# A change to a kernel

A Trainium2 kernel in Tile. Each change is traced through the code before it is run; then its result is given, and at the end why.

## The inputs

From the reference program:

~~~python
D_MODEL = 1024
BATCH = 1
SEQ = 256
DEPTH = 2
N_MEM = 256
D_FF = 2816
EPS = 1e-6
GLA_HEADS = 4
GLA_DK = D_MODEL // 2 // GLA_HEADS
GLA_DV = D_MODEL // GLA_HEADS
GLA_GATE_RANK = 16
GLA_GATE_TAU = 16.0
GLA_CHUNK = 64
MLA_HEADS = 8
MLA_Q_RANK = 384
MLA_KV_RANK = 256
MLA_NOPE = 128
MLA_ROPE = 64
MLA_DV = 128
ROPE_BASE = 10000.0
Q_BLOCK = 128
MEM_HEADS = 4
MEM_DH = 128
MEM_Q_WIDTH = MEM_HEADS * MEM_DH
MIX_WIDTH = D_MODEL + MEM_Q_WIDTH
GLA_WIDTHS = (GLA_HEADS * GLA_DK, GLA_HEADS * GLA_DK, GLA_HEADS * GLA_DV,
              GLA_GATE_RANK, GLA_HEADS * GLA_DV, MEM_Q_WIDTH)
GLA_IN = sum(GLA_WIDTHS)
GLA_SPLITS = tuple(int(c) for c in np.cumsum(GLA_WIDTHS)[:-1])
MLA_WIDTHS = (MLA_Q_RANK, MLA_KV_RANK, MLA_ROPE, MEM_Q_WIDTH)
MLA_IN = sum(MLA_WIDTHS)
MLA_SPLITS = tuple(int(c) for c in np.cumsum(MLA_WIDTHS)[:-1])
N_GLA = (DEPTH + 1) // 2
N_MLA = DEPTH // 2
DEPTH_2 = 1
D_MIX = D_MODEL
D_LRU = D_MIX // 2
LRU_HEADS = 8
CONV_WIDTH = 4
LRU_C = 8.0
def setup_inputs(seed=0):
    out = dict(first_inputs(seed))
    for name, value in second_inputs(seed + 1).items():
        if name != "x":
            out[name + "_2"] = value
    return out
def setup_inputs(seed=0):
    import zlib
    import numpy as np
    out = dict(_drawn_inputs(seed))
    spreads = {}
    factors = {'ffn1_norm': 3.083,
     'ffn2_norm': 3.936,
     'mem_norm': 7.709,
     'memq_norm': 8.0,
     'memk_norm': 8.0,
     'gla_out_norm': 4.093,
     'mla_q_norm': 8.0,
     'mla_kv_norm': 8.0,
     'mla_qn_norm': 8.0,
     'mla_qr_norm': 8.0,
     'mla_kn_norm': 8.0,
     'mla_kr_norm': 8.0,
     'norm1_g_2': 4.01,
     'conv_b_2': 3.542,
     'lru_ba_f_2': 29.041,
     'lru_bx_f_2': 27.014,
     'lru_ba_b_2': 33.028,
     'lru_bx_b_2': 21.443,
     'norm2_g_2': 4.974,
     'normf_g_2': 22.856}
    for name, (base, spread) in spreads.items():
        noise = np.random.default_rng([zlib.crc32(name.encode()), seed]).standard_normal(out[name].shape)
        drawn = base * np.exp(spread * noise) if base else spread * noise
        out[name] = __import__('jax').numpy.asarray(drawn.astype(out[name].dtype))
    for name, factor in factors.items():
        out[name] = (out[name] * factor).astype(out[name].dtype)
    return out
~~~

## The kernel

This version passes the check below. Parts that the changes do not touch are left out, as marked.

~~~python
from collections import deque
from contextlib import ExitStack
import numpy as np
import concourse.bass as bass
import concourse.tile as tile
from concourse import mybir
F32 = mybir.dt.float32
F32R = mybir.dt.float32r
I32 = mybir.dt.int32
AF = mybir.ActivationFunctionType
OP = mybir.AluOpType
AX = mybir.AxisListType
P = 128
S = 256
D = 1024
KD = 8
# ... lines 17 to 64 left out
def _pack(I):
    A = {}
    A["xT"] = np.ascontiguousarray(I["x"][0].reshape(S, KD, P).transpose(2, 1, 0))
    A["memT"] = np.ascontiguousarray(I["mem"][0].reshape(S, KD, P).transpose(2, 1, 0))
# ... lines 69 to 77 left out
    A["g_qk"] = np.ascontiguousarray(
        _ws(g[:, :1024]).reshape(4, 2, P, KD, P).transpose(0, 2, 1, 3, 4)).reshape(4, P, 2048)
    A["g_v"] = _rows2(g[:, 1024:2048])
    low = np.zeros((P, KD, P), np.float32)
    low[:, :, :16] = g[:, 2048:2064].reshape(KD, P, 16).transpose(1, 0, 2)
    A["g_low"] = low.reshape(1, P, 1024)
    A["g_r"] = np.ascontiguousarray(
        _ws(g[:, 2064:3088]).reshape(4, 2, P, KD, P).transpose(0, 2, 1, 3, 4)).reshape(4, P, 2048)
# ... lines 86 to 95 left out
    A["w_in2"] = np.ascontiguousarray(
        _ws(I["w_in_2"]).reshape(6, 2, P, KD, P).transpose(0, 2, 1, 3, 4)).reshape(6, P, 2048)
# ... lines 98 to 106 left out
    A["e_gate"] = np.ascontiguousarray(I["w_gate_2"]).reshape(NE, KD, P, 2048)
    A["e_up"] = np.ascontiguousarray(I["w_up_2"]).reshape(NE, KD, P, 2048)
# ... lines 109 to 129 left out
    cst[:, o:o + w] = I["w_router_2"].reshape(KD, P, NE).transpose(1, 0, 2).reshape(P, P)
# ... lines 131 to 155 left out
        self.slot = None
# ... lines 157 to 164 left out
class Step:
    def __init__(self, act, dve, f, pe=0.0, need=(), key=None, lat=0.0, da=False, free=False):
        self.act, self.dve, self.f, self.pe, self.key, self.lat, self.da, self.free = act, dve, f, pe, key, lat, da, free
        self.need = (need,) if isinstance(need, str) else need
class Build:
# ... lines 170 to 177 left out
    def task(self, fn, pieces=(), units=(), **k):
        self.tasks.append(Task(fn, pieces, units, **k))
    def stream(self, *steps):
        self.streams.append([max(self.t_act, self.t_dve), deque(steps)])
    def mark(self, key):
        self.done[key] = max(self.t_act, self.t_dve)
    def account(self, act, dve, pe=0.0, ready=0.0, da=False, lat=0.0):
# ... lines 185 to 188 left out
        for eng, c in ((("t_dve", dve / 2), ("t_act", act), ("t_dve", dve / 2)) if da else (("t_act", act), ("t_dve", dve))):
# ... lines 190 to 193 left out
        return t + lat
# ... lines 195 to 198 left out
    def emit_step(self, st):
        x = st[1].popleft()
        st[0] = self.account(x.act, x.dve, x.pe, self.ready(st[0], x), x.da, x.lat)
        x.f()
        if x.key:
            self.done[x.key] = st[0]
    def ready(self, t, x):
        return max([0.0 if x.free else t] + [self.done[k] for k in x.need])
    def drip(self):
        go = True
        while go:
            go = False
            for st in self.streams:
# ... lines 212 to 215 left out
                t = self.t_pe if x.pe else self.t_dve if x.da or not x.act else self.t_act
# ... lines 217 to 224 left out
    def ensure(self, *keys):
        for key in keys:
            if key in self.done:
                continue
            for st in self.streams:
                if any(x.key == key for x in st[1]):
                    while key not in self.done:
                        self.ensure(*st[1][0].need)
                        self.emit_step(st)
                    break
            else:
                raise AssertionError(key)
    def flush(self):
        for st in self.streams:
            while st[1]:
                self.ensure(*st[1][0].need)
# ... lines 241 to 260 left out
    def split(self, p, free):
        nc = self.nc
        assert p.unit.tile is not None
        raw = p.unit.tile[:, p.off:p.off + p.w]
        t = self.split_p.tile([P, 2, 1024], F32R, name="ws", tag="ws", bufs=SPLIT_BUFS)
        p.H, p.L = t[:, 0, :p.w], t[:, 1, :p.w]
        nc.scalar.copy(p.H, raw)
        nc.vector.tensor_tensor(p.L, raw, p.H.bitcast(F32), op=OP.subtract)
# ... lines 269 to 311 left out
    def ws_task(self, pieces, fn, cur):
        def go():
            ps = self.ps().rearrange("p (a t) -> p a t", a=2)
            n = len(pieces)
            first = True
            xH, xL = cur["hH"], cur["hL"]
            for k in range(KD):
                for s, p in enumerate(pieces):
                    H = p.H.rearrange("p (k m) -> p k m", k=KD)
                    L = p.L.rearrange("p (k m) -> p k m", k=KD)
                    self.mm3(ps[:, s], H[:, k], L[:, k], xH[:, k], xL[:, k], first, k == KD - 1 and s == n - 1)
                    first = False
                if self.mid and k == self.mid[0][0]:
                    self.mid.popleft()[1]()
            if "bc" in cur:
                fn(ps)
                return
            if "wait" not in cur:
                cur["wait"] = []
                self.mid.append((4, lambda: self.norm_tok(cur)))
                self.mid.append((1, lambda: self.norm_bc(cur)))
            cur["wait"].append(lambda: fn(ps))
        self.task(go, pieces)
        return self.tasks[-1]
    def rows_tasks(self, pieces, kper, width, nblk, banks, cur, fn, at=None):
        st = {}
        nk = len(pieces) * kper
        nw = width // nblk
        for i, p in enumerate(pieces):
            def go(i=i, p=p):
                if i == 0:
                    st["b"] = {(m, n): banks(m, n) for m in range(2) for n in range(nblk)}
                H = p.H.rearrange("p (k n) -> p k n", k=kper)
                L = p.L.rearrange("p (k n) -> p k n", k=kper)
                xH, xL = cur["hH"], cur["hL"]
                for kk in range(kper):
                    k = i * kper + kk
                    for m in range(2):
                        ms = slice(m * P, (m + 1) * P)
                        for n in range(nblk):
# ... lines 352 to 354 left out
                            mm(o, xH[:, k, ms], H[:, kk, ns], start=(k == 0), stop=False)
                            mm(o, xH[:, k, ms], L[:, kk, ns], start=False, stop=False)
                            mm(o, xL[:, k, ms], H[:, kk, ns], start=False, stop=(k == nk - 1))
                if i == len(pieces) - 1:
                    fn(st["b"])
            self.task(go, [p])
# ... lines 361 to 365 left out
    def norm_bank(self, b, gname, hH, hL, st):
        nc, x = self.nc, self.x
        for c in (2 * b, 2 * b + 1):
            g = self.col(gname, c)
            nc.scalar.activation(hH[:, c], x[:, c], AF.Copy, scale=g)
            nc.vector.scalar_tensor_tensor(hL[:, c], x[:, c], g, hH[:, c].bitcast(F32), op0=OP.mult, op1=OP.subtract)
        self.sq_bank(b, st)
    def sq_bank(self, b, st):
        nc, x = self.nc, self.x
        sq = self.h_p.tile([P, 512], F32, name="sq", tag="sq", bufs=2)
# ... lines 376 to 378 left out
        else:
            if b == 1:
                st["acc"] = self.h_p.tile([P, 512], F32, name="sqa", tag="sqa", bufs=1)
# ... lines 382 to 417 left out
        nc.scalar.copy(bc, ps[:, :S])
        return bc
    def x_bank(self, b, y, factor):
        nc = self.nc
        xv = self.x[:, 2 * b:2 * b + 2].rearrange("p a t -> p (a t)")
        if factor == 1.0:
            nc.vector.tensor_tensor(xv, y, xv, op=OP.add)
        else:
            nc.vector.scalar_tensor_tensor(xv, y, factor, xv, op0=OP.mult, op1=OP.add)
    def new_h(self):
        hH = self.h_p.tile([P, KD, S], F32R, name="hH", tag="hH", bufs=1)
        hL = self.h_p.tile([P, KD, S], F32R, name="hL", tag="hL", bufs=1)
        return hH, hL
    def y_start(self):
        self.y = [self.ps(f"y{b}") for b in range(4)]
        self.y_first = True
    def y_chunk(self, p, aH, aL):
        if self.y_first:
            self.y_start()
        for d in range(KD):
            o = self.y[d // 2][:, (d % 2) * S:(d % 2 + 1) * S]
# ... lines 439 to 456 stand in the diff
        gu, dd = self.A[f"gu{w}{i}"], self.A[f"dd{w}{i}"]
        cur = self.cur
        GU = [self.halves(gu[f]) for f in range(NF)]
        DD = [p for j in range(NF // 2) for p in self.halves(dd[j])]
        a = {}
        def up(f):
            def evac(ps):
                t = self.t_p.tile([P, 2, S], F32, name="gu", tag="gu", bufs=3)
                nc.vector.tensor_tensor(t, ps, cur["bc"][:, None, :].to_broadcast([P, 2, S]), op=OP.mult)
                nc.scalar.activation(t[:, 0], t[:, 0], AF.Silu)
                nc.vector.tensor_tensor(t[:, 1], t[:, 0], t[:, 1], op=OP.mult)
                aH = self.t_p.tile([P, S], F32R, name="aH", tag="aH", bufs=5)
                aL = self.t_p.tile([P, S], F32R, name="aL", tag="aL", bufs=5)
                nc.scalar.copy(aH, t[:, 1])
                nc.vector.tensor_tensor(aL, t[:, 1], aH.bitcast(F32), op=OP.subtract)
                a[f] = (aH, aL)
                self.charge(0.6, 1.3)
            self.ws_task(GU[f], evac, cur)
        def down(f):
            self.task(lambda: self.y_chunk(DD[f], *a.pop(f)), [DD[f]])
        lag = 3
# ... lines 478 to 486 left out
    def tail(self, ch, factor, nxt):
        st = {}
        def go():
            if nxt is not None:
                st["hH"], st["hL"] = self.new_h()
            self.y_tail([(p, *f()) for p, f in ch], factor,
                        (lambda b: self.norm_bank(b, nxt, st["hH"], st["hL"], st)) if nxt is not None else (lambda b: None))
        self.task(go, [p for p, _ in ch])
        self.cur = st
# ... lines 496 to 511 left out
        mx = self.sm_p.tile([P, 8], F32, name="mx", tag="mx", bufs=4)
# ... lines 513 to 540 left out
    def mem_begin(self, i):
        nc = self.nc
        st = self.mem = {}
        mu = Unit(self.A["memT"].rearrange("p k t -> p (k t)"))
        def load():
            raw = mu.tile.rearrange("p (k t) -> p k t", k=KD)
            H = self.mem_p.tile([P, KD, S], F32R, name="mH", tag="mH", bufs=1)
            L = self.mem_p.tile([P, KD, S], F32R, name="mL", tag="mL", bufs=1)
            st["hH"], st["hL"] = H, L
            if i == 0:
                sq = self.t_p.tile([P, 2, 1024], F32, name="msq", tag="msq", bufs=1)
            def chunk(c):
                g = self.col(f"mem_norm{i}", c)
                nc.scalar.activation(H[:, c], raw[:, c], AF.Copy, scale=g)
                nc.vector.scalar_tensor_tensor(L[:, c], raw[:, c], g, H[:, c].bitcast(F32), op0=OP.mult, op1=OP.subtract)
# ... lines 556 to 563 left out
            steps = [Step(0.4, 0.4, lambda c=c: chunk(c), free=True) for c in range(KD)]
            if i == 0:
                steps += [Step(1.0, 0, lambda b=b: square(b)) for b in range(2)] + [Step(0, 0, add, lat=4), Step(0, 0.1, sums, 1.7)]
            self.stream(*steps, Step(0, 0, lambda: self.release(mu)))
        self.task(load, units=[mu], hold=True)
    def mem_kv(self, i, tk, tv, before, done, at=None):
        nc = self.nc
        pieces = [p for j in range(4) for p in self.halves(self.A[f"kv{i}"][j])]
        def evac(b):
            before()
            if tk == tv:
                t = self.h_p.tile([P, 2, 2, 512], F32, name="mkv", tag=tk, bufs=1)
# ... lines 576 to 586 left out
    def heads_T(self, rows, nh, gain, name, tag, owner, pool=None, need=(), T=None):
        nc = self.nc
        box = {}
        def pair(h0):
# ... lines 591 to 598 left out
            for h in (0, 1):
                for m in range(2):
                    nc.tensor.transpose(ps[:, h, m * P:(m + 1) * P], rows(m, h0 + h), self.ident)
# ... lines 602 to 636 left out
    def gla(self, nxt):
        nc, A = self.nc, self.A
        i, cur = 0, self.cur
# ... lines 640 to 650 left out
        self.task(begin)
# ... lines 652 to 667 left out
        self.ws_task(self.halves(A["g_qk"][0]), qk(0), cur)
        self.ws_task(self.halves(A["g_low"][0]), low, cur)
        for j in range(1, 4):
            self.ws_task(self.halves(A["g_qk"][j]), qk(j), cur)
# ... lines 672 to 710 left out
        def gates():
            lam_begin, lam_steps = self.log_lam()
            self.stream(
                Step(0.6, 0.6, lambda: z(0), 0.9, "low"),
                Step(0.6, 0.6, lambda: z(1), 0.9, free=True),
                Step(2.3, 0, lambda: (nc.scalar.activation(g["ab"], g["ab"], AF.Exp, scale=-1.0), lam_begin()), key="lam"),
# ... lines 717 to 719 left out
                Step(0, 1.1, diff, key="diff", lat=1.2))
            self.stream(
# ... lines 722 to 727 left out
                Step(0, 1.1, lambda: pk("3", nc.vector), key="3"),
                Step(0, 1.1, lambda: pq("4"), key="4", free=True))
            lam_steps[0].need = ("lam",)
            self.stream(*lam_steps)
            k3 = lambda h: Step(0.3, 0.35, lambda: k3s(h), 0.65, ("3", "12") if h == 0 else (), f"k3{h}", free=h > 0)
            self.stream(*[k3(h) for h in range(4)])
        self.task(gates)
        ms = [{} for _ in range(4)]
        ss = {}
        def v_done(b):
# ... lines 738 to 745 left out
            o = lambda h: Step(0.7, 0.6, lambda: outs(h), 1.4, ("4", f"st{h}"), key=f"out{h}", free=True)
            self.stream(sts(0), sts(1), o(0), sts(2), o(1), sts(3), o(2), o(3))
        self.rows_tasks([p for j in range(4) for p in self.halves(A["g_v"][j])], 1, 1024, 2,
                        lambda m, n: self.ps(f"y{2 * m + n}"), cur, v_done)
        def qm_done(b):
            self.ensure("12", "4")
# ... lines 752 to 759 left out
        def r_evac(j):
            def evac(ps):
                if j % 2 == 0:
                    self.ensure("k33")
# ... lines 764 to 767 left out
                if j == 3:
                    self.stream(
                        Step(2.3, 0, lambda: silu(0), lat=2.5),
                        Step(1.0, 0, lambda: silu(1), key="r", lat=3, free=True))
                    self.stream(Step(1.5, 0.2, o_root, 0, ("out0", "out1", "out2", "out3", "r"), key="oroot", lat=5))
            return evac
        for j in range(4):
            self.ws_task(self.halves(A["g_r"][j]), r_evac(j), cur)
        def kv_done():
            v = lambda m: self.mk[:, m].rearrange("p (h d) -> p h d", h=4)
            self.stream(*[Step(0.5, 0.6, lambda m=m: self.row_sums(v(m), 4, P, ss["k"][:, 4 * m:4 * m + 4]), key=f"ks{m}", free=m > 0) for m in range(2)])
            self.mem_heads(ss["k"], i, "gq")
            S = lambda h, need=(): Step(0.9, 1.4, lambda: self.mem_s(h, ms[h]), 0.9, need, f"s{h}", da=True, free=h > 0)
            X = lambda h: Step(0.55, 0, lambda: self.mem_x(h, ms[h]), 0.45, f"s{h}", f"x{h}", free=True)
            O = lambda h: Step(0.3, 0.35, lambda: self.mem_o(h, ms[h]), 0.9, f"x{h}", f"o{h}", free=True)
            self.stream(
                S(0, ("mkT2", "qmT2")), S(1), X(0), S(2), X(1), O(0), S(3), X(2), O(1), X(3), O(2), O(3))
        self.mem_kv(i, "gbc", "mv", lambda: self.ensure("out3", "qmT2"), kv_done,
                    {6: lambda: self.task(lambda: (oT(0), oT(1)))})
# ... lines 787 to 834 left out
        WO = [p for j in range(6) for p in self.halves(A[f"wo{i}"][j])]
# ... lines 836 to 841 left out
        def oT(h):
            self.ensure("oroot")
# ... lines 844 to 850 left out
            H, L = g["hl"][:, h % 2, 0], g["hl"][:, h % 2, 1]
            nc.vector.tensor_tensor(t, ps.rearrange("p c m t -> p c (m t)"), g["r", h // 2][:, 2 * (h % 2):2 * (h % 2) + 2], op=OP.mult)
            nc.scalar.copy(H, t)
            nc.vector.tensor_tensor(L, t, H.bitcast(F32), op=OP.subtract)
            for c in range(2):
                g["oT", 2 * h + c] = (H[:, c], L[:, c])
        for c in range(8):
            self.task(lambda c=c: self.y_chunk(WO[c], *g["oT", c]), [WO[c]])
            if c in (1, 3):
                self.task(lambda h=(c + 3) // 2: oT(h))
        def mem_y(h):
            self.ensure(f"o{h}")
            return ms[h]["o"]
        for h in range(2):
            self.task(lambda h=h: self.y_chunk(WO[8 + h], *mem_y(h)), [WO[8 + h]])
        self.tail([(WO[8 + h], lambda h=h: mem_y(h)) for h in (2, 3)], 1.0, nxt)
    def qm_heads(self, qm, ss, i, tq, **k):
        v = lambda m: qm[:, m].rearrange("p (h d) -> p h d", h=4)
        self.stream(*[Step(0.5, 0.6, lambda m=m: self.row_sums(v(m), 4, P, ss[:, 8 + 4 * m:12 + 4 * m]), key=f"qs{m}", free=m > 0) for m in range(2)])
        self.stream(*self.heads_T(lambda m, h: qm[:, m, h * P:(h + 1) * P], 4, f"memq{i}", "qmT", tq, self, **k))
    def mem_heads(self, ss, i, tk, **k):
# ... lines 872 to 878 left out
        self.stream(Step(0.3, 0.3, root, 0, ("ks0", "ks1", "qs0", "qs1"), key="sc", lat=2.2))
        self.stream(*self.heads_T(lambda m, h: self.mk[:, m, h * P:(h + 1) * P], 4, f"memk{i}", "mkT", tk, self, need="sc", **k))
    def mla(self, nxt):
        nc, A = self.nc, self.A
        i, cur = 1, self.cur
# ... lines 884 to 899 left out
        self.task(begin)
# ... lines 901 to 908 left out
        def kq_done(b):
# ... lines 910 to 935 left out
            self.stream(Step(0.3, 0.3, kr_sums), Step(0, 0, kr_rope, 0, "kroots", lat=3), Step(0.3, 0, kr_T, 0.25, key="krT"))
# ... lines 937 to 940 left out
        self.rows_tasks([p for j in range(4) for p in self.halves(A["m_kq"][j], 576)], 1, 576, 2,
                        lambda m, n: self.ps(f"y{2 * m + n}"), cur, kq_done,
                        {2: lambda: self.task(lambda: self.norm_tok(cur)), 4: lambda: self.task(lambda: self.norm_bc(cur))})
# ... lines 944 to 955 left out
        def c_norm(which):
            ps = self.ps()
            c0, c1, w, name = (0, 3, 384, "rq") if which == "q" else (3, 5, 256, "rk")
            for m in range(2):
                for c in range(c0, c1):
                    nc.tensor.matmul(ps[:, m:m + 1], g["csq"][:, c, m * P:(m + 1) * P], self.ones[:, 0:1],
                                     start=(m == 0 and c == c0), stop=(m == 1 and c == c1 - 1), skip_group_check=True)
            g[name] = self.rstd_from(ps[:, 0:2], 2, w, name)
        C = [self.halves(A["m_c"][j])[0] for j in range(5)]
        self.ws_task(C[3:5], c_evac(3, 2), cur)
        self.ws_task(C[0:2], c_evac(0, 2), cur)
        self.task(lambda: c_norm("k"))
        self.ws_task(C[2:3], c_evac(2, 1), cur)
        def low_rank(pieces, nk, c0, n, r, dst, done=None):
            def go():
                b = [self.ps() for _ in range(2)]
                mm = nc.tensor.matmul
                for k in range(nk):
                    p, o = pieces[k // 2], (k % 2) * 512
                    for m in range(2):
                        ms = slice(m * P, (m + 1) * P)
                        mm(b[m], g["cH"][c0 + k][:, ms], p.H[:, o:o + 512], start=(k == 0), stop=False)
                        mm(b[m], g["cH"][c0 + k][:, ms], p.L[:, o:o + 512], start=False, stop=False)
                        mm(b[m], g["cL"][c0 + k][:, ms], p.H[:, o:o + 512], start=False, stop=(k == nk - 1))
# ... lines 980 to 985 left out
            self.task(go, pieces)
        def rows(name, w):
            def get(n):
                if n == 0:
                    p, tag = (self.h_p, {"v": "hH", "kn": "hL"}[name]) if name in ("v", "kn") else (self.mx, name)
# ... lines 991 to 994 left out
        kn, qn, qr, vv = rows("kn", 1024), rows("qn", 1024), rows("qr", 512), rows("v", 1024)
# ... lines 996 to 1008 left out
        def k_done():
# ... lines 1010 to 1014 left out
            self.stream(*[Step(1.0, 1.2, lambda m=m: self.row_sums(qn3(m), 8, P, g["A"][:, 0, m]), 0, "qn", free=True) for m in range(2)],
                        *[Step(0.5, 0.6, lambda m=m: self.row_sums(qr3(m), 8, 64, g["B"][:, m]), 0, "qr", free=True) for m in range(2)],
                        Step(0.4, 0.5, q_roots),
                        Step(0, 0, lambda: (self.scale_rows(qr3(0), g["B"][:, 0], 8, 64, nc.gpsimd),
                                            rope(qr3(0), 8, g["rtq"], 0, nc.gpsimd)), lat=4.6, key="rope0"),
# ... lines 1020 to 1022 left out
            self.stream(*[Step(1.0, 1.2, lambda m=m: self.row_sums(kn3(m), 8, P, g["A"][:, 1, m]), free=m > 0) for m in range(2)],
                        Step(0.4, 0.3, k_roots, key="kroots"),
# ... lines 1025 to 1036 left out
        self.task(lambda: c_norm("q"))
        ukv(1, kn, 1, done=k_done)
        uq(0, qn, 0)
        def qn_done():
            self.mark("qn")
            rows = lambda o: lambda m, h: g["qn"][:, m, (o + h) * P:(o + h + 1) * P]
            self.stream(*self.heads_T(rows(0), 4, "qn", "qTa", None, g, need="qr", T=lambda: ta()[:, 0:4]))
            self.stream(*self.heads_T(rows(4), 4, "qn", "qTb", "qTb", g))
# ... lines 1045 to 1048 left out
        def kv_done():
            v = lambda m: self.mk[:, m].rearrange("p (h d) -> p h d", h=4)
            self.stream(*[Step(0.5, 0.6, lambda m=m: self.row_sums(v(m), 4, P, ss["k"][:, 4 * m:4 * m + 4], "pr"), key=f"ks{m}", free=m > 0) for m in range(2)])
# ... lines 1052 to 1081 left out
        WO = [p for j in range(6) for p in self.halves(A[f"wo{i}"][j])]
        fs = [(s_, x_, o_, h) for h in range(8)] + [(self.mem_s, self.mem_x, self.mem_o, h) for h in range(4)]
        sts = [{} for _ in range(12)]
        def att(t):
            def go():
                if t == 0:
                    self.ensure("kT6", "qTa2", "qrTa0", "qrTb0", "krT")
                if t in (3, 4, 5):
                    self.ensure(*{3: ("qTb2",), 4: ("sc",), 5: ("qmT2", "mkT2")}[t])
# ... lines 1091 to 1095 left out
            self.task(go)
        LAG = (0, 2, 3)
        self.mem_kv(i, "hL", "hL", lambda: self.ensure("kT6"), kv_done, {4: lambda: att(0), 5: lambda: att(1), 6: lambda: att(2)})
        for t in range(3, 15):
            att(t)
            c = t - 4
            if 0 <= c < 10:
                self.task(lambda c=c: self.y_chunk(WO[c], *sts[c]["o"]), [WO[c]])
        self.tail([(WO[c], lambda c=c: sts[c]["o"]) for c in (10, 11)], 1.0, nxt)
    def second_begin(self):
# ... lines 1106 to 1115 left out
        nc.gpsimd.tensor_tensor(self.wr, self.cst[:, o:o + P].rearrange("p (c e) -> p c e", c=KD),
                                self.cst[:, n:n + KD][:, :, None].to_broadcast([P, KD, NE]), op=OP.mult)
    def second(self):
        nc, A = self.nc, self.A
        cur, lw = self.cur, {}
# ... lines 1121 to 1123 left out
        def prep():
            lw.update(self.lw)
            g["up"] = t4("lup", 260)
# ... lines 1127 to 1134 left out
        self.task(prep)
        def bcm(n=2):
            return cur["bc"][:, None, :].to_broadcast([P, n, S])
        def conv(ch):
            u, c = g["up"][:, ch], g["c"][:, ch]
            nc.scalar.activation(c, u[:, 0:S], AF.Identity, scale=self.col("conv_w", ch), bias=self.col("conv_b", ch))
            for k in range(1, 4):
                nc.vector.scalar_tensor_tensor(c, u[:, k:k + S], self.col("conv_w", 4 * k + ch), c, op0=OP.mult, op1=OP.add)
        def gate(d, w, c2):
            dst, bn = (g["r" + d], "ba_") if w == "a" else (g["i" + d], "bx_")
            ps = self.ps().rearrange("p (a t) -> p a t", a=2)
            for s in range(2):
                ch = 2 * c2 + s
                nc.tensor.matmul(ps[:, s], lw[w + d][:, ch * P:(ch + 1) * P], g["c"][:, ch], start=True, stop=True)
            for s in range(2):
                ch = 2 * c2 + s
                nc.scalar.activation(dst[:, ch], ps[:, s], AF.Sigmoid, bias=self.col(bn + d, ch))
        def decay(d, c2, f):
            n0 = 0 if d == "f" else 4
            for ch in (2 * c2, 2 * c2 + 1):
                if f == "e":
                    nc.scalar.activation(g["a" + d][:, ch], g["r" + d][:, ch], AF.Exp, scale=self.ls[:, n0 + ch:n0 + ch + 1])
                else:
                    nc.scalar.activation(g["r" + d][:, ch], g["r" + d][:, ch], AF.Tanh, scale=self.nls[:, n0 + ch:n0 + ch + 1])
        f_ = lambda z: z.rearrange("p h t -> p (h t)")
        def m1(d):
            nc.gpsimd.tensor_tensor(g["i" + d], g["i" + d], g["c"], op=OP.mult)
        def m2(d):
            t = t4("lc")
            nc.scalar.activation(t, g["a" + d], AF.Square)
            nc.vector.scalar_tensor_tensor(f_(g["r" + d]), f_(t), 1.0, f_(g["r" + d]), op0=OP.add, op1=OP.mult)
        def m3(d):
            nc.scalar.activation(g["r" + d], g["r" + d], AF.Sqrt)
        def m4(d):
            nc.vector.tensor_tensor(g["i" + d], g["i" + d], g["r" + d], op=OP.mult)
        def scan(d, c2):
            h, a, b = g["r" + d], g["a" + d], g["i" + d]
            r = slice(None, None, 1 if d == "f" else -1)
            for ch in (2 * c2, 2 * c2 + 1):
# ... lines 1174 to 1185 stand in the diff
            nc.vector.tensor_tensor(L, t, H.bitcast(F32), op=OP.subtract)
            g["yT", ch] = (H, L)
        def u_evac(j):
            def evac(ps):
                nc.vector.tensor_tensor(g["up"][:, 2 * j:2 * j + 2, 2:2 + S], ps, bcm(), op=OP.mult)
                self.charge(0, 0.65)
                self.stream(*[Step(0.4, 1.0, lambda c=c: conv(c), key=f"c{c}", free=True) for c in (2 * j, 2 * j + 1)])
                if j == 1:
# ... lines 1194 to 1210 stand in the diff
            self.ws_task(W[j], u_evac(j), cur)
        def g_evac(j):
            def evac(ps):
                if j == 0:
                    g["gt"] = t4("lgt")
                nc.vector.tensor_tensor(g["gt"][:, 2 * j:2 * j + 2], ps, bcm(), op=OP.mult)
                self.charge(0, 0.65)
                if j == 1:
                    self.mark("gt")
            return evac
# ... lines 1221 to 1227 stand in the diff
                nc.vector.tensor_tensor(f, ps, bcm(), op=OP.mult)
                self.charge(0, 0.65)
                def fold():
                    nc.vector.tensor_tensor(g["fo"][:, js, 0, 1:P], f[:, :, 1:P], f[:, :, S - 1:P:-1], op=OP.add)
# ... lines 1232 to 1243 stand in the diff
            ps = self.ps().rearrange("p (r k e) -> p r k e", r=2, k=2)
            for r in range(2):
                gr = 2 * j + r
                nc.tensor.matmul(ps[:, r, 0], g["fo"][:, gr, 0], lw["fd"][:, 0:P], start=(r == 0), stop=True, skip_group_check=True)
                nc.tensor.matmul(ps[:, r, 1], g["fz"][:, gr], lw["fd"][:, 0:P], start=False, stop=False, skip_group_check=True)
                nc.tensor.matmul(ps[:, r, 1], g["fo"][:, gr, 1], lw["fd"][:, P:S], start=False, stop=(r == 1), skip_group_check=True)
            t = self.mx.tile([P, 2, 2, P], F32, name="fab", tag="fab", bufs=2)
            nc.scalar.copy(t, ps)
            g["ab", j] = t
        def four2(gr):
# ... lines 1254 to 1260 stand in the diff
        WO = [p for j in range(4) for p in self.halves(A["wo2"][j])]
# ... lines 1262 to 1271 stand in the diff
        lam = self.cst[:, o:o + 8]
        e, s, s2, acc, mn = (self.lam[:, j] for j in range(5))
        self.ls, self.nls = self.lam[:, 5], self.lam[:, 6]
        def begin():
            nc.scalar.activation(e, lam, AF.Abs)
            nc.scalar.activation(e, e, AF.Exp, scale=-1.0)
        def quotient():
            nc.vector.tensor_scalar(s, e, 2.0, None, op0=OP.add)
            nc.vector.reciprocal(s, s)
            nc.vector.tensor_tensor(s, s, e, op=OP.mult)
            nc.vector.tensor_tensor(s2, s, s, op=OP.mult)
            nc.vector.memset(acc, 1.0 / 19.0)
        def series(*ks):
            for k in ks:
                nc.vector.tensor_tensor(acc, acc, s2, op=OP.mult)
                nc.vector.tensor_scalar(acc, acc, 1.0 / k, None, op0=OP.add)
        def end():
            nc.vector.tensor_tensor(acc, acc, s, op=OP.mult)
            nc.vector.tensor_scalar(mn, lam, 0.0, None, op0=OP.min)
            nc.vector.scalar_tensor_tensor(acc, acc, -2.0, mn, op0=OP.mult, op1=OP.add)
            nc.vector.tensor_scalar(self.ls, acc, 8.0, None, op0=OP.mult)
# ... lines 1293 to 1295 left out
    def route_bank(self, b):
        nc, x, st = self.nc, self.x, self.rt
        if b == 0:
            st["xH"] = self.h_p.tile([P, 2, D], F32R, name="xH", tag="hH", bufs=1)
            st["xL"] = self.h_p.tile([P, 2, D], F32R, name="xL", tag="hL", bufs=1)
# ... lines 1301 to 1311 left out
        for m in range(2):
            sq = self.h_p.tile([P, 512], F32, name="sq", tag="sq", bufs=2)
            nc.scalar.activation(sq[:, :S], pv[:, m], AF.Square, accum_out=st["ss"][:, m, b:b + 1])
        def rows():
            bs = slice(b * S, (b + 1) * S)
            nc.scalar.copy(st["xH"][:, :, bs], pv)
            nc.vector.tensor_tensor(st["xL"][:, :, bs], pv, st["xH"][:, :, bs].bitcast(F32), op=OP.subtract)
        if b < 3:
            rows()
        else:
            st["rows"] = rows
    def route(self):
        nc, st = self.nc, self.rt
        def go():
            T = lambda n, shape, dt=F32: self.m_p.tile(shape, dt, name=n, tag=n, bufs=1)
            tok, mx, junk = T("rtok", [P, 2]), T("rmx", [P, 8]), T("rj", [P, 1])
            lg = st["lg"][:, :2 * NE].rearrange("p (m e) -> p m e", m=2)
            nc.vector.tensor_reduce(tok, st["ss"], axis=AX.X, op=OP.add)
            nc.scalar.activation(tok, tok, AF.Sqrt, bias=self.eps[:, 0:1], scale=1.0 / D)
            nc.scalar.activation(junk, self.eps, AF.Exp)
            nc.vector.tensor_reduce(mx[:, 0:2], lg, axis=AX.X, op=OP.max)
            nc.vector.reciprocal(tok, tok)
            nc.vector.scalar_tensor_tensor(mx[:, 2:4], mx[:, 0:2], -1.0, tok, op0=OP.mult, op1=OP.mult)
            ex, af = T("rex", [P, 2, NE]), T("raf", [P, 2, NE])
# ... lines 1336 to 1344 stand in the diff
            wk, m8 = T("wk", [NE, S]), [T(f"m8{r}", [NE, 8]) for r in range(4)]
            cur = pa
            for r in range(4):
                nc.vector.max(m8[r], cur)
                nc.vector.match_replace(wk, m8[r], cur, -1.0)
                cur = wk
            sel, sl = T("sel", [NE, S]), T("sl", [NE, S])
            nc.vector.tensor_scalar(sel, wk, -0.5, None, op0=OP.is_lt)
            nc.vector.tensor_tensor_scan(sl, self.onesr[:NE], sel, 0.0, OP.mult, OP.add)
            nc.vector.tensor_tensor(sl, sl, sel, op=OP.mult)
            pr = self.ps()[:, :2 * NE].rearrange("p (m e) -> p m e", m=2)
            for m in range(2):
                nc.tensor.transpose(pr[:, m], sl[:, m * P:(m + 1) * P], self.ident[:NE, :NE])
            st["oh"] = oh = T("oh", [P, 2, NE, CAP], F32R)
            for h in range(2):
                hs = slice(8 * h, 8 * h + 8)
                for m in range(2):
                    nc.vector.tensor_tensor(oh[:, m, hs], self.iota[:, None, :].to_broadcast([P, 8, CAP]),
# ... lines 1363 to 1369 stand in the diff
            nc.gpsimd.tensor_copy(st["ta"][:, :, :, 1], af)
        self.task(go)
    def gather(self, c, h):
        nc, st = self.nc, self.rt
        ps = self.ps()[:, :S]
        n = 0
        for m in range(2):
            for t in (st["xH"], st["xL"]):
                nc.tensor.matmul(ps, t[:, m, c * P:(c + 1) * P], st["oh"][:, m, 8 * h:8 * h + 8].rearrange("p e s -> p (e s)"),
                                 start=(n == 0), stop=(n == 3))
                n += 1
        dst, gn = st["xin"][:, c, h * S:(h + 1) * S], self.col("norm2", c)
        if c % 2:
            nc.scalar.activation(dst, ps, AF.Copy, scale=gn)
        else:
            nc.vector.tensor_scalar(dst, ps, gn, None, op0=OP.mult)
    def experts(self):
        nc, A, st = self.nc, self.A, self.rt
        Y = {}
        def start():
            idr = self.m_p.tile([P, P], F32R, name="idr", tag="idr", bufs=1)
            nc.scalar.copy(idr, self.ident)
# ... lines 1392 to 1415 left out
        self.task(fin)
    def expert(self, e, Y):
        nc, A, st = self.nc, self.A, self.rt
        G = [Unit(A["e_gate"][e, k]) for k in range(KD)]
        U = [Unit(A["e_up"][e, k]) for k in range(KD)]
# ... lines 1421 to 1435 left out
        def gu(k, which):
            def go():
# ... lines 1438 to 1440 left out
                for j in range(4):
                    nc.tensor.matmul(b[which][j * 32:(j + 1) * 32], st["xin"][:, k, es], u.tile[:, j * 512:(j + 1) * 512],
                                     start=(k == 0), stop=(k == KD - 1))
            self.task(go, units=[(G if which == "g" else U)[k]])
# ... lines 1445 to 1450 left out
                nc.tensor.transpose(ps[:, c * P:(c + 1) * P], sg[:, c * P:(c + 1) * P], self.ident)
            b["aT"] = self.m_p.tile([P, 4, P], F32, name="eaT", tag="eaT", bufs=2)
            nc.vector.tensor_copy(b["aT"], ps.rearrange("p (c t) -> p c t", c=4))
        def down(c):
            def go():
                if c == 0:
                    b["d"] = [self.ps() for _ in range(2)]
                for n in range(2):
                    for j in range(4):
                        u = Dn[c][j // 2]
                        o = (j % 2) * D + n * 512
                        nc.tensor.matmul(b["d"][n][j * 32:(j + 1) * 32], b["aT"][:, c, j * 32:(j + 1) * 32], u.tile[:, o:o + 512],
                                         start=(c == 0), stop=(c == 3))
            self.task(go, units=Dn[c])
        def fin():
            eo = self.m_p.tile([P, 2, 512], F32, name="eo", tag="eo", bufs=1)
            nc.scalar.activation(eo[:, 0], b["d"][0], AF.Copy, scale=b["ta"][:, 1:2])
            nc.vector.tensor_scalar(eo[:, 1], b["d"][1], b["ta"][:, 1:2], None, op0=OP.mult)
            for n in range(2):
                for m in range(2):
                    nc.tensor.matmul(Y[m, n], b["cw"][:, m * P:(m + 1) * P], eo[:, n], start=False, stop=(e == NE - 1), skip_group_check=True)
# ... lines 1472 to 1483 stand in the diff
            down(c)
        self.task(fin)
    def emit(self):
        nc, tc, A = self.nc, self.tc, self.A
        with ExitStack() as es:
            pool = lambda name, **k: tc.tile_pool(name=name, bufs=1, **k)
            self.psum = es.enter_context(pool("psum", space=bass.MemoryType.PSUM))
            const = es.enter_context(pool("const"))
            self.sm_p = es.enter_context(pool("small"))
            raw = es.enter_context(pool("raw"))
            es.enter_context(tc.manual_schedule())
            self.x = const.tile([P, KD, S], F32, name="x")
            for b in range(4):
                nc.sync.dma_start(out=self.x[:, 2 * b:2 * b + 2], in_=A["xT"][:, 2 * b:2 * b + 2])
            def ld(name, shape, dt=F32, src=None, eng=None):
                t = const.tile(shape, dt, name="c_" + name)
                (eng or nc.gpsimd).dma_start(out=t, in_=A[name] if src is None else src)
                return t
            self.cst = ld("cst", [P, NCST], eng=nc.scalar)
            bcast = lambda n, w: bass.AP(tensor=A[n].tensor, offset=A[n].offset, ap=[[0, P], [1, w]])
            self.ones = const.tile([P, P], F32, name="ones")
            nc.vector.memset(self.ones, 1.0)
# ... lines 1506 to 1510 left out
            self.wr = const.tile([P, KD, NE], F32, name="wr")
# ... lines 1512 to 1533 left out
            open_("h_p", "hp", "right")
            st = {}
            self.cur = st
            def first():
                st["hH"], st["hL"] = self.new_h()
                for b in range(4):
                    self.norm_bank(b, "ffn1_norm0", st["hH"], st["hL"], st)
            self.task(first)
            self.task(consts)
            up = self.upto
            def inside(attr, name, f):
                self.task(lambda: (open_(attr, name), self.done.clear()))
                f()
                self.task(lambda: close_(attr))
            def layer(i, mixer):
                self.task(lambda: open_("mem_p", "mem"))
                inside("t_p", "tp", lambda: self.ffn(i, 1, f"mix_norm{i}", {6: lambda: self.mem_begin(i)}))
                inside("mx", "mix", lambda: mixer(f"ffn2_norm{i}"))
                self.task(lambda: close_("mem_p"))
# ... lines 1553 to 1566 left out
            def after_gather():
                self.free += [(self.h_p, "hH", 1), (self.h_p, "hL", 1)]
                self.pump()
            self.after_gather = after_gather
            phases = [
# ... lines 1572 to 1574 left out
                lambda: (self.task(ahead), inside("t_p", "tp", lambda: self.ffn(1, 2, "norm1"))),
                lambda: (inside("mx", "lru", self.second), self.task(moe), self.route()),
# ... lines 1577 to 1582 left out
            if up is not None:
                if True:
                    nc.sync.dma_start(out=self.out.rearrange("a s d -> (a s d)").rearrange("(p c t) -> p c t", p=P, c=KD), in_=self.x)
# ... lines 1586 to 1598 left out
~~~

## The check

Each version is built for the chip and then run in the instruction-level simulator with its race detector on. The run must end, and the outputs must be finite and agree with the reference within bounds. A version can fail by a data race, a semaphore race, a deadlock, NaN or inf, wrong values, a read of memory that it has not written, or a refusal by the build. The simulator fills memory that was never written with NaN and refuses most reads of bytes that still belong to an earlier tile. Tile gives a tile its slot at its first write; tiles of one tag take their slots in the order in which the code first writes them, while other ready work may be reordered; a deadlock over slots is found when the kernel is built.

## Change 1, to the kernel above

~~~diff
--- before.py
+++ after.py
@@ -439,18 +439,23 @@
             self.mm3(o, p.H[:, d * P:(d + 1) * P], p.L[:, d * P:(d + 1) * P], aH, aL,
                      self.y_first and d % 2 == 0, False)
         self.y_first = False
-    def y_tail(self, ch, factor, after):
+    def y_tail(self, ch, factor, after, between=False):
         for b in range(4):
             for d in (2 * b, 2 * b + 1):
                 o = self.y[b][:, (d % 2) * S:(d % 2 + 1) * S]
                 for n, (p, aH, aL) in enumerate(ch):
                     self.mm3(o, p.H[:, d * P:(d + 1) * P], p.L[:, d * P:(d + 1) * P], aH, aL,
                              False, d % 2 == 1 and n == len(ch) - 1)
-        self.x_bank(0, self.y[0], factor)
-        for b in range(4):
-            if b < 3:
+            if between:
+                self.x_bank(b, self.y[b], factor)
+                if b:
+                    after(b - 1)
+        if not between:
+            self.x_bank(0, self.y[0], factor)
+            for b in range(3):
                 self.x_bank(b + 1, self.y[b + 1], factor)
-            after(b)
+                after(b)
+        after(3)
         self.y_first = True
     def ffn(self, i, w, nxt, extra=()):
         nc = self.nc
@@ -1174,12 +1179,13 @@
                 nc.vector.tensor_tensor_scan(h[:, ch, r], a[:, ch, r], b[:, ch, r], 0.0, OP.mult, OP.add)
         def hsum():
             nc.vector.tensor_tensor(g["rf"], g["rf"], g["rb"], op=OP.add)
-        def y_pair(tag, j):
-            if j == 0:
-                g[tag] = self.h_p.tile([P, 4, 2, S], F32R, name="ly" + tag, tag=tag, bufs=1)
-            return g[tag][:, j, 0], g[tag][:, j, 1]
+        def y_pair(tags, j):
+            for t in tags:
+                if j == 0:
+                    g["y" + t] = self.mx.tile([P, 4, 260 if t == "lup" else S], F32R, name="y" + t, tag=t, bufs=1)
+            return [g["y" + t][:, j, 0:S] for t in tags]
         def merge(ch):
-            H, L = y_pair("hL", ch)
+            H, L = y_pair(("laf", "lab"), ch)
             t = g["gt"][:, ch]
             nc.vector.tensor_tensor(t, t, g["rf"][:, ch], op=OP.mult)
             nc.scalar.copy(H, t)
@@ -1194,17 +1200,17 @@
                     self.stream(
                         *[Step(0.8, 0, lambda w=w, c2=c2, d=d: gate(d, w, c2), 1.5, (f"c{2 * c2}", f"c{2 * c2 + 1}"), f"{w}{d}{c2}", free=True)
                           for c2 in range(2) for w in "xa" for d in "fb"],
-                        Step(2.3, 0, lambda: nc.scalar.activation(g["gt"], g["gt"], AF.Gelu_apprx_tanh), 0, "gt"),
                         *[Step(2.0 if (d, c2) == ("f", 0) else 0.8, 0, lambda c2=c2, d=d, f=f: decay(d, c2, f), key=f"{f}{d}", free=True)
                           for f in "et" for d in "fb" for c2 in range(2)],
                         Step(0.95, 1.1, lambda: m2("f"), 0, ("mf", "mb"), free=True),
                         Step(0.95, 1.1, lambda: m2("b")),
                         *[Step(2.2 if d == "f" else 0.95, 0, lambda d=d: m3(d), key="q" + d) for d in "fb"])
                     self.stream(*[Step(0, 0, lambda d=d: m1(d), 0, f"x{d}1", f"m{d}", lat=2.3) for d in "fb"])
+                    self.stream(Step(2.3, 0, lambda: nc.scalar.activation(g["gt"], g["gt"], AF.Gelu_apprx_tanh), 0, ("gt", "qb"), "gelu"))
                     self.stream(*[x for d in "fb" for x in [Step(0, 1.1, lambda d=d: m4(d), 0, "q" + d)] + [
                         Step(0, 1.1, lambda d=d, c2=c2: scan(d, c2)) for c2 in range(2)]],
                         Step(0, 1.1, hsum),
-                        *[Step(0.4, 0.7, lambda c=c: merge(c), 0, "f3" if c == 0 else (), f"y{c}", da=True, free=c > 0) for c in range(4)])
+                        *[Step(0.4, 0.7, lambda c=c: merge(c), 0, "gelu" if c == 0 else (), f"y{c}", da=True, free=c > 0) for c in range(4)])
             return evac
         W = [self.halves(A["w_in2"][j]) for j in range(6)]
         for j in range(2):
@@ -1221,7 +1227,7 @@
         def f_evac(j):
             def evac(ps):
                 if j == 0:
-                    self.ensure("c3")
+                    self.ensure("c1", "c3")
                     g["fx"] = t4("lup", 260)
                 js = slice(2 * j, 2 * j + 2)
                 f = g["fx"][:, js, 0:S]
@@ -1232,12 +1238,10 @@
                     nc.vector.tensor_tensor(g["fo"][:, js, 1, 1:P], f[:, :, 1:P], f[:, :, S - 1:P:-1], op=OP.subtract)
                     nc.gpsimd.tensor_copy(g["fo"][:, js, 0, 0:1], f[:, :, 0:1])
                     nc.gpsimd.tensor_copy(g["fz"][:, js, 0:1], f[:, :, P:P + 1])
-                self.stream(Step(0, 0.7, fold, lat=0.3),
-                            Step(0.6, 0, lambda: four1(j), 2.4),
+                self.stream(Step(0, 0.7, fold, lat=0.3, key=f"fold{j}"),
+                            Step(0.6, 0, lambda: four1(j), 2.4, "fold1"),
                             *[Step(0.4, 0.4, lambda r=r: four2(2 * j + r), 0.9, key=f"f{2 * j + r}", free=r > 0) for r in range(2)])
             return evac
-        for j in range(2):
-            self.ws_task(W[2 + j], g_evac(j), cur)
         for j in range(2):
             self.ws_task(W[4 + j], f_evac(j), cur)
         def four1(j):
@@ -1254,7 +1258,7 @@
             ps = self.ps()[:, :S]
             for k in range(2):
                 nc.tensor.matmul(ps, g["ab", gr // 2][:, gr % 2, k], lw["ft"][:, k], start=(k == 0), stop=(k == 1))
-            H, L = y_pair("hH", gr)
+            H, L = y_pair(("lup", "lgt"), gr)
             nc.scalar.copy(H, ps)
             nc.vector.tensor_tensor(L, ps, H.bitcast(F32), op=OP.subtract)
             g["yT", 4 + gr] = (H, L)
@@ -1262,10 +1266,14 @@
         def y(c):
             self.ensure(f"f{c - 4}" if c > 3 else f"y{c}")
             return g["yT", c]
-        for c in (4, 5, 6, 7, 0, 1):
+        for c in (4, 5, 6, 7):
+            self.task(lambda c=c: self.y_chunk(WO[c], *y(c)), [WO[c]])
+        for j in range(2):
+            self.ws_task(W[2 + j], g_evac(j), cur)
+        for c in (0, 1):
             self.task(lambda c=c: self.y_chunk(WO[c], *y(c)), [WO[c]])
         self.rt = {}
-        self.task(lambda: self.y_tail([(WO[c], *y(c)) for c in (2, 3)], 1.0, self.route_bank), [WO[2], WO[3]])
+        self.task(lambda: self.y_tail([(WO[c], *y(c)) for c in (2, 3)], 1.0, self.route_bank, True), [WO[2], WO[3]])
     def log_lam(self):
         nc = self.nc
         o = CST["lam_f"][0]
@@ -1336,9 +1344,9 @@
             for m in range(2):
                 nc.scalar.activation(ex[:, m], lg[:, m], AF.Exp, bias=mx[:, 2 + m:3 + m], scale=tok[:, m:m + 1],
                                      accum_out=mx[:, 4 + m:5 + m])
-            st["rows"]()
             nc.vector.reciprocal(mx[:, 6:8], mx[:, 4:6])
             nc.vector.tensor_tensor(af, ex, mx[:, 6:8][:, :, None].to_broadcast([P, 2, NE]), op=OP.mult)
+            st["rows"]()
             pa = self.ps()[:NE, :S]
             for m in range(2):
                 nc.tensor.transpose(pa[:, m * P:(m + 1) * P], af[:, m], self.ident)
@@ -1363,7 +1371,7 @@
                                             pr[:, m, hs, None].to_broadcast([P, 8, CAP]), op=OP.is_equal)
                 if h == 0:
                     st["xin"] = T("xin", [P, KD, NE * CAP])
-                    for c in range(KD):
+                    for c in range(2):
                         self.gather(c, 0)
             st["ta"] = T("rta", [P, 2, NE, 2])
             nc.gpsimd.tensor_copy(st["ta"][:, :, :, 0], tok[:, :, None].to_broadcast([P, 2, NE]))
@@ -1472,12 +1480,15 @@
         for k in range(KD):
             gu(k, "g")
             gu(k, "u")
-            if e == 0:
+            if e == 0 and k + 2 < KD:
+                self.task(lambda k=k: self.gather(k + 2, 0))
+            if e == 1:
                 self.task(lambda k=k: self.gather(k, 1))
-            if k == 0:
+            if k == 4:
                 self.task(comb)
         if e == 0:
             self.task(st["start"])
+        if e == 1:
             self.task(self.after_gather)
         self.task(act)
         for c in range(4):
~~~

### Trace

1. Hunks in order.
- `y_tail` gains `between`: it interleaves `x_bank(b)` and `after(b-1)` with the matmuls into banks y0..y3.
- `y_pair` allocates two tiles in `self.mx` by tag instead of one in `h_p`; `merge` now uses `laf`/`lab`.
- The Gelu step moves to its own stream with needs `("gt","qb")` and key `gelu`; merge 0 needs `gelu` instead of `f3`.
- `f_evac` ensures `c1` as well as `c3`; `four1` needs `fold1`; the g tasks move after chunks 4..7.
- `four2` uses tags `lup`/`lgt`; the tail call passes True.
- `route`: `st["rows"]()` moves below `af`; only gathers 0 and 1 stay there.
- `expert`: first-half gathers 2..7 go into e=0, second-half gathers and `after_gather` into e=1, `comb` to k=4.

2. Is the default `y_tail` altered for other callers? With `between` False: x_bank 0; then x1, after 0; x2, after 1; x3, after 2; after 3. The old loop gave the same sequence, so `tail` keeps its behaviour.

3. With `between` True: the matmuls of y0, x0; the matmuls of y1, x1, after(0); those of y2, x2, after(1); those of y3, x3, after(2); then after(3). Each `x_bank(b)` reads y[b] only after its closing matmul has been issued. `after(b)` still follows `x_bank(b+1)`, so a y bank that `route_bank` could reuse has been read just as far as before. Different banks are involved, and Tile orders accesses within a tile. The Trainium skill's PSUM page puts collisions and `first_mm` clearing at bank × quadrant, and two live tiles do not share a bank. Where `st["lg"]` lives is left out.

4. Does early `route_bank(0)` overwrite something the remaining tail matmuls need? It first writes `xH`/`xL` in tags `hH`/`hL`. Tail operands are now `g["yT", 2]` and `g["yT", 3]`, which live in `laf`/`lab`. The last readers of the normalised `hH`/`hL` are the W[2], W[3] tasks, issued before chunks 0 and 1. The slots are therefore free in emission order, and no cycle forms.

5. W tasks now run u0, u1, f0, f1, chunks 4..7, g0, g1, chunks 0, 1, tail. In `ws_task`, u0 appends mids (4, norm_tok), (1, norm_bc); u1 pops norm_tok at k=4; f0 pops norm_bc at k=1. The lines that run `cur["wait"]` are left out, but W[2] previously stood in the same third place. After its loop f0 finds `"bc" in cur` and calls `f_evac(0)`, by which time both `u_evac` calls have made their conv streams.

6. `f_evac(0)`: `self.ensure("c1", "c3")` forces c0, c1 and then c2, c3. `g["fx"] = t4("lup", 260)` then takes the slot of `g["up"]`, with all four readers already emitted. Without `c1`, a late conv 0 or 1 would read a displaced tile; this line closes that.

7. `lup` again: `four2(0)` creates `ylup` `[P,4,260]` F32R, the same bytes as `fx`. Readers of `fx` are fold 0 and fold 1, and writers are f_evac 0 and 1. `four1(0)` now needs `fold1`, so both folds and both evacuations precede `four2(0)`. `ensure("f0")` reaches `four1(0)`, calls `ensure("fold1")`, finds it at the head of stream j=1 and emits it. No AssertionError arises.

8. Could `four2(2)` run before `four2(0)`, raising a KeyError on `g["ylup"]`? Both streams unblock at fold1. Stream j=0 is earlier in `self.streams`, and its `four1(0)` comes first at equal readiness; stream j=1 would need to emit both `four1(1)` and `four2(2)` before j=0 emits `four2(0)`. The chooser in `drip` is partly left out; the printed `for st in self.streams:` favours j=0, and chunk 4's `ensure("f0")` also favours it. Nothing printed inverts the order.

9. `lgt`: `four2(0)` makes `ylgt` first, and `g_evac(0)` makes `gt` later. Its readers are chunks 4, 5, 6, 7; each calls `ensure("f0")`..`("f3")`, and all four tasks precede g0. So gt's first write waits only for earlier matmuls. No later read of `g["yT", 4..7]` exists, since the tail reads 2 and 3. Views are `[:, j, 0:S]`, and H and L are fully written for each j before use.

10. `laf`/`lab`: `merge(0)` replaces decay tiles `g["af"]`, `g["ab"]`, assuming the left-out allocations use these tags. Their last readers are the four `scan` calls, earlier in merge's own stream; `m2` precedes through `qf`/`qb`. If the tags were new, the code would only use more space. Keys: `g["ylaf"]` does not collide with `g["ab", j]`. Output by `nc.scalar.copy` and DVE into F32R SBUF is the operand form the old pair had. `mx` closes after the tail task, so these tiles outlive all their matmuls.

11. Can Gelu lead to an ensure of the unmarked `gt`? `ensure("y0")` is called from chunk 0, after g1's `self.mark("gt")`. Chunks 4..7 only force f and fold streams. At merge 0, `ensure("gelu")` finds `gt` done and `qb` already emitted for the earlier `m4("b")`. The gate chain no longer contains Gelu, so decays do not need `gt`. Merge multiplies `g["gt"]` after Gelu; values are unchanged.

12. PSUM during g0, g1: y0..y3 are open with accumulation, and `self.ps()` supplies the g banks, as `ffn` does between up and down tasks. Chunk 4 starts each y bank, chunk 0 continues it, and the tail stops it. One start per bank remains.

13. `route`: `rows` writes columns 768..1023 of `xH`/`xL` before `pa` is taken and before any gather. The number of PSUM tiles live at each `ps()` call is unchanged.

14. Gathers: route does c=0, 1. In e=0, after gu(0) comes c=2, after gu(1) c=3, after gu(5) c=7. `gu(k)` reads `st["xin"][:, k, es]`: k=2 after c=2 was issued at k=0; k=7 after c=7 at k=5. All are written before use. In e=1, c=0..7 of half 1 are issued; experts 8..15 use those columns, six experts later.

15. `after_gather` hands `hH`/`hL` to raw weights only after e=1's eighth gather, so no gather reads a reassigned slot. `comb` at k=4 still precedes `fin`, the printed reader of `b["cw"]` and `b["ta"]`. One gather per k beside the g and u banks repeats the pressure that e=0 had.

16. Weighing: no fault is met. The riskiest new access is `gt` taking the slot of `ylgt`, closed by placing the g tasks after chunks 4..7; next is `ylup` over `fx`, closed by the `fold1` need. The remaining doubt is hidden tags in `prep` and the `drip` chooser. The forecast is a pass.

Verdict before the run: it passes the check (chance of passing: 85 in 100).

### Result

The version passed the check.

## Why change 1 passed

A near version deadlocked:

~~~text
DeadlockException: Deadlock detected!
Tile raw1_12107 (needed by I-12108, InstDMACopy from kernel.py::254) is waiting for a slot of tag 'raw1' (without tag= or offset=, a tile's tag is its name) of pool 'raw' (bufs=1); all of that tag's slots are held by raw1_11560.
Tile lup_12102 (needed by I-12103, InstTensorTensor from kernel.py::1234) is waiting for a slot of tag 'lup' (without tag= or offset=, a tile's tag is its name) of pool 'lru' (bufs=1); all of that tag's slots are held by lup_11893.
If the tiles on a line above must be live at the same time, raise bufs= for their tag or give some of them another tag.
  line 1606, in kernel: with tile.TileContext(nc) as tc:
~~~

From that version to this one:

~~~diff
--- before.py
+++ after.py
@@ -1228,5 +1228,5 @@
             def evac(ps):
                 if j == 0:
-                    self.ensure("c3")
+                    self.ensure("c1", "c3")
                     g["fx"] = t4("lup", 260)
                 js = slice(2 * j, 2 * j + 2)
~~~

The weak point is `g["fx"] = t4("lup", 260)`, which takes the slot of `g["up"]`. That slot is freed only after `conv` 0 to 3 have read `g["up"]`. The streams pair `c0`,`c1` and `c2`,`c3`, and `ensure` emits only from the stream that holds the named key, up to that key, and from other streams only for a step's `need`; the conv steps have none. `ensure("c3")` therefore says nothing about `c0` and `c1`; `"c1"` also brings out `c0`, which stands before it.

The near version had `self.ensure("c3")` alone. Its message has `lup_12102`, needed by an InstTensorTensor at `kernel.py::1234`, waiting for `lup_11893`. By the diff's line counts that instruction is `nc.vector.tensor_tensor(f, ps, bcm(), op=OP.mult)`, the first write of `fx`. `ensure` skips a key that is done, and the two versions differ only by `"c1"`, so conv 1 had not yet been emitted there: its Vector instructions then stood behind a write that waited for them. The `raw1` line is likely a follow-on; the message does not link the two.

The kernel before change 1 also had `ensure("c3")`. There the two g tasks stood between the u and f tasks, likely giving `drip` time to emit `c0` and `c1`. Moving them removed that, and `"c1"` replaces it. The rule comes from the code and the message.

On a chip. No chip run of this version is shown, and a pass in the simulator leaves that open.

The trace in hindsight. The forecast was right. Step 6 decided it: it names `"c1"` as the closing line. Its consequence is false: "a late conv 0 or 1 would read a displaced tile"; the near run shows a slot deadlock found at build, with the old tile still holding `lup`. Step 14's "six experts later" is false by count: expert 8 is seven after expert 1; six experts lie between.

Step 5 rests on left-out lines that run `cur["wait"]`, step 8 on part of `drip`, steps 7 and 10 on unseen tags and shapes in `prep` and in `t4`, whose definition is left out. Step 16 ranks `gt` over `ylgt` first, while the neighbour failed at `fx` over `up`. The pass settles, for this build and simulator run, the doubts about `drip` order and hidden tags.

To carry over. When tasks are moved so that a tile reuses a slot sooner, check that every pending reader of the old tile, in each separate stream, is emitted before the new tile's first write; ensuring the last key of one stream does not cover another, except for what a step's `need` brings out.
